# A change to a kernel

A Trainium2 kernel in raw Bass. Each change is traced through the code before it is run; then its result is given, and at the end why.

## The inputs

From the reference program:

~~~python
D_MODEL = 1024
BATCH = 1
SEQ = 256
DEPTH = 1
EPS = 1e-6
GRID_W = 64
D_MIX = D_MODEL
GLA_HEADS = 4
GLA_DK = 64
GLA_DV = 128
GLA_KEY_WIDTH = GLA_HEADS * GLA_DK
GLA_WIDTH = GLA_HEADS * GLA_DV
GLA_GATE_RANK = 16
GLA_GATE_NORM = 16.0
GLA_CHUNK = 64
ATT_HEADS = 8
ATT_KV_HEADS = 2
ATT_HEAD_DIM = 64
ATT_WIDTH = ATT_HEADS * ATT_HEAD_DIM
ATT_KV_WIDTH = ATT_KV_HEADS * ATT_HEAD_DIM
Q_BLOCK = 128
ROPE_THETA = 10000.0
N_GROUPS = 8
EXPERTS_PER_GROUP = 8
N_EXPERTS = N_GROUPS * EXPERTS_PER_GROUP
TOP_K = 2
D_EXPERT = 512
MOE_BLOCK = 128
IN_SIZES = (GLA_KEY_WIDTH, GLA_KEY_WIDTH, GLA_WIDTH, GLA_WIDTH,
            GLA_GATE_RANK, GLA_GATE_RANK,
            ATT_WIDTH, ATT_KV_WIDTH, ATT_KV_WIDTH)
D_IN = 2336
N_MEM = 256
NORM_EPS = 1e-6
NEG_INF = -1e30
MIX_WIDTH = D_MODEL
MOBA_WIDTH = MIX_WIDTH // 2
RET_WIDTH = MIX_WIDTH - MOBA_WIDTH
MOBA_HEAD_DIM = 64
MOBA_HEADS = MOBA_WIDTH // MOBA_HEAD_DIM
MOBA_BLOCK = 256
MOBA_TOPK = 3
MOBA_Q_BLOCK = 32
def setup_inputs(seed=0):
    out = dict(first_inputs(seed))
    for name, value in second_inputs(seed + 1).items():
        if name != "x":
            out[name + "_2"] = value
    return out
def setup_inputs(seed=0):
    import zlib
    import numpy as np
    out = dict(_drawn_inputs(seed))
    spreads = {}
    factors = {'gla_up_fwd_bias': 2.936,
     'gla_out_gain': 3.78,
     'q_norm_gain': 2.859,
     'k_norm_gain': 2.768,
     'b_group': 4.863,
     'b_expert': 5.897,
     'att_out_gain': 4.025,
     'norm2_gain': 2.816}
    for name, (base, spread) in spreads.items():
        noise = np.random.default_rng([zlib.crc32(name.encode()), seed]).standard_normal(out[name].shape)
        drawn = base * np.exp(spread * noise) if base else spread * noise
        out[name] = __import__('jax').numpy.asarray(drawn.astype(out[name].dtype))
    for name, factor in factors.items():
        out[name] = (out[name] * factor).astype(out[name].dtype)
    return out
~~~

## The kernel

This version passes the check below. Parts that the changes do not touch are left out, as marked.

~~~python
from contextlib import ExitStack
import numpy as np
import concourse.bass as bass
from concourse import mybir
F32 = mybir.dt.float32
I32 = mybir.dt.int32
ALU = mybir.AluOpType
ACT = mybir.ActivationFunctionType
AX = mybir.AxisListType
P = 128
SEQ, D = 256, 1024
TT = SEQ // P
KD = D // P
EPS = 1e-6
GLA_H, GLA_DK, GLA_DV, GLA_CHUNK, GLA_RANK = 4, 64, 128, 64, 16
GATE_NORM = 16.0
GQA_H, GQA_KV, HD = 8, 2, 64
# ... lines 18 to 21 left out
C_MQ, C_MK, C_MV, C_RQ, C_RK, C_RV, C_RG = 0, 512, 1024, 1536, 1792, 2048, 2560
IN2_UNITS = [C_MQ, C_MK, C_MV, C_RQ, C_RV, C_RG]
MOBA_GROUPS = [(0, (0, 2, 4, 6)), (0, (1, 3, 5, 7)), (1, (0, 2)), (1, (1, 3)), (1, (4, 6)), (1, (5, 7))]
POST_SLOTS = (2, 3, 4, 5, 0)
# ... lines 26 to 37 left out
RING, SLOT = 6, 4096
# ... lines 39 to 46 left out
PRE_UNITS = 8
FAR = 4096.0
GQA_PAIRS = [(0, 2), (1, 3), (4, 6), (5, 7)]
MOE_UNITS = [(part, q) for q in range(BATCH) for part in ("gate", "up", "down")]
assert len(MOE_UNITS) == 2 * RING
def shape_constants():
# ... lines 53 to 56 left out
    half = GLA_CHUNK // 2
# ... lines 58 to 83 left out
    at, n = {}, 0
    for name, a in cols.items():
        at[name] = (n, n + a.shape[1])
        n += a.shape[1]
    c1 = np.concatenate([np.asarray(a, f) for a in cols.values()], 1)
# ... lines 89 to 110 left out
def build(nc, t_in, consts, out):
    c1_at, c2_at = consts["c1_at"], consts["c2_at"]
    with ExitStack() as ctx:
        def sb(name, cols, dt=F32):
            return ctx.enter_context(nc.sbuf_tensor(name, [P, cols], dt))
        sems, counted = {}, {}
        for signal, stages in (
# ... lines 118 to 120 left out
                ("tp", "n1 mm mix n2 pm mix2 pc pf"),
                ("Ta", "n1 mm mix n2 pm mix2 pc cmix pf"),
                ("Tv", "n1 mm mix n2 pm mix2 pc cmix pf")):
            base = 0
            for group in stages.split():
                names = group.split("+")
# ... lines 127 to 134 stand in the diff
                    counted[f"{stage}_{signal}"] = ("all_" + signal, base, 1)
                    base += n
        for signal in ("sc", "nm", "exp", "scaled", "ptp", "PT", "pv"):
            for stage, base in (("gqa", 0), ("moba", 8), ("cross", 14)):
                counted[f"{stage}_{signal}"] = ("attention_" + signal, base, 1)
        for signal, name in (("gs_mm", "sc"), ("gs_tp", "ptp"), ("gs_act", "exp"), ("gs_dve", "PT")):
            counted[signal] = ("attention_" + name, 22, 1)
        for signal, base in (("gu_mm", 0), ("down_mm", 4), ("down_fin", 8)):
            counted[signal] = ("ffn_mm", base, 1)
        for signal, name, base in (("w1_second", "late_in0", 0), ("w1_third", "late_in1", 0),
# ... lines 145 to 150 stand in the diff
            if stage in ("p1", "silu11", "p7", "p5", "silu384"):
                return at("gs_act", 5 * i + 1 + ("p1", "silu11", "p7", "p5", "silu384").index(stage))
            if stage == "sums":
                return at("gs_dve", max(4 * i - 2, 1))
            return at("gs_dve", {"mult11": 4 * i + 3, "join": 4 * i + 4, "mult384": 4 * i + 5}[stage] - (i == last))
        for signal in ("moe_g", "moe_gu", "moe_d"):
            counted[signal] = (signal, 1, 1)
        def S(name):
            name = counted.get(name, (name,))[0]
            if name not in sems:
                sems[name] = ctx.enter_context(nc.semaphore(name))
            return sems[name]
        def at(name, value):
            _, base, stride = counted.get(name, (name, 0, 1))
            return S(name), base + stride * value
# ... lines 166 to 170 left out
        mix_ = sb("mix", TT * D)
        mix = mix_.rearrange("p (t d) -> p t d", t=TT)
        big = sb("big", 6144)
        aux = sb("aux", 8192)
        c1 = sb("c1", consts["c1"].shape[1])
# ... lines 176 to 190 left out
        bank = [ctx.enter_context(nc.psum_tensor(f"bank{i}", [P, 512], F32)) for i in range(8)]
# ... lines 192 to 257 left out
        proj2 = big[:, :].rearrange("p (t c) -> p t c", t=TT)
# ... lines 259 to 264 left out
        dead = c1_at["cum_f"][0]
# ... lines 266 to 271 left out
        in2_scale = stat[:, 112:114]
        mem_junk = aux[:, 1024:3072].rearrange("p (t d) -> p t d", t=TT)
        att_sq = [mix[:, 0, 0:512], mem_junk[:, 1, 0:512]]
        att_fold = [v[:, 0:P] for v in att_sq]
# ... lines 276 to 281 stand in the diff
        m_probsT = [post_scratch[:, 3072:3584], post_scratch[:, 3584:4096]]
        moba_oT = [proj2[:, t, C_MQ:C_MQ + 512] for t in range(TT)]
        r_qT = aux[:, 2048:2560].rearrange("p (r s) -> p r s", r=2)
        r_kT = aux[:, 2560:3072].rearrange("p (r s) -> p r s", r=2)
        probs2 = aux[:, 3072:3584].rearrange("p (i c) -> p i c", i=2)
        probsT2 = aux[:, 3584:4096].rearrange("p (i c) -> p i c", i=2)
# ... lines 288 to 295 left out
        down_T = 2 * [aux[:, 3072:6144], aux[:, 0:3072]] + [aux[:, 3072:6144], aux[:, 6144:7680]]
# ... lines 297 to 311 left out
                     6: ("out_mm", TT + 1), 7: ("out_mm", TT + 2)}
        G2 = PRE_UNITS + len(MOE_UNITS)
        post = []
# ... lines 315 to 321 stand in the diff
            cols_unit(t_in["w_cq_2"][0], 512 * u, "cq_mm", 2 * u + 2)
        for u in range(2):
            cols_unit(t_in["w_co_2"][0], 512 * u, "co_mm", TT + u + 1)
        for u in range(N_GU):
            w = t_in["w_gate_up_2"][0]
            post.append(((chunks(w)[:, :, GU_COLS * u:GU_COLS * (u + 1)],
                          chunks(w)[:, :, D_FF + GU_COLS * u:D_FF + GU_COLS * (u + 1)]),
                         lambda s: s.rearrange("p (k w c) -> p k w c", k=KD, w=2),
                         *(("gu_mm", 2 * u + 2) if u < GU_FIRST else ("gs_mm", 7 * (u - GU_FIRST) + 7))))
# ... lines 331 to 336 stand in the diff
                    [gs_T[i % 2][:, 1024 * m:1024 * (m + 1)].rearrange("p (k w c) -> p k w c", k=4, w=2) for m in range(3)])
        def gate_up_bank(i, m):
            return bank[(4 * (i + 1) + m) % 7][:, 0:SEQ]
        def gate_up_buffers(i):
            b = (xn_flat[:, 0:1536], aux[:, 6144:7680])[i % 2]
# ... lines 342 to 346 left out
        gs_x = [[xT[:, 4 * j:4 * j + 4, t * P:(t + 1) * P] for j in range(2)] for t in range(TT)]
# ... lines 348 to 358 left out
        def post_slot(u):
            return slot(POST_SLOTS[u % POST_RING])
        def post_wait(eng, u):
            eng.wait_ge(*at(f"w2_in{u % POST_RING}", 32 * (u // POST_RING + 1)))
        block = ctx.enter_context(nc.Block())
        @block.sync
        def _(sp):
            for t in range(TT):
                sp.dma_start(x[:, t, :], x_rows[:, t, :]).then_inc(S(f"x_in{t}"), 16)
            for g, (c, n) in enumerate(IN_UNITS):
                src = chunks(t_in["w_in"][0])[:, :, c:c + n]
                dst = slot(g)[:, 0:KD * n].rearrange("p (k c) -> p k c", k=KD)
                if g == 0:
                    for k, signal in enumerate(FIRST_QUARTERS):
                        sp.dma_start(dst[:, 2 * k:2 * k + 2, :], src[:, 2 * k:2 * k + 2, :]).then_inc(S(signal), 16)
                else:
                    sp.dma_start(dst, src).then_inc(S(f"w1_in{g}"), 16)
# ... lines 376 to 380 left out
            def moe_load(u, expert):
                part, _ = MOE_UNITS[u]
                w = t_in["w_" + part][0, expert].rearrange("e (p k) c -> p (e k c)", p=P)
                sp.dma_start(slot(PRE_UNITS + u), w).then_inc(S(f"moe_in{u % RING}"), 16)
            def last_load(expert):
                w = t_in["w_down"][0, expert].rearrange("e (p k) c -> p (e k c)", p=P)
                dst, h = slot(PRE_UNITS + 2 * RING - 1), SLOT // 2
                sp.dma_start(dst[:, 0:h], w[:, 0:h]).then_inc(S(f"moe_in{RING - 1}"), 16)
                sp.dma_start(dst[:, h:], w[:, h:]).then_inc(S("moe_half"), 16)
            def moe_slot_free(u, done):
                part, q = MOE_UNITS[u - RING]
                n = done + q + 1 if u >= RING else done - BATCH + q + 1
                sp.wait_ge(*at({"gate": "moe_g", "up": "moe_gu", "down": "moe_d"}[part], n))
# ... lines 394 to 396 left out
            def resident(dst, k, n, c, signal):
                sp.dma_start(dst.rearrange("p (k c) -> p k c", k=n), rows[:, k:k + n, c:c + D]).then_inc(S(signal), 16)
# ... lines 399 to 446 left out
            for u, (src, view, signal, value) in enumerate(post):
                if u < POST_RING:
                    part, q = MOE_UNITS[RING + (POST_SLOTS[u] - G2) % RING]
                    sp.wait_ge(S("moe_d" if part == "down" else "moe_gu"), rounds * NE + (q + 2 - BATCH))
                else:
                    sp.wait_ge(*at(post[u - POST_RING][2], post[u - POST_RING][3]))
                dst = view(post_slot(u))
                if isinstance(src, tuple):
                    for w in range(2):
                        sp.dma_start(dst[:, :, w, :], src[w]).then_inc(S(f"w2_in{u % POST_RING}"), 16)
                else:
                    h = src.shape[1] // 2
                    sp.dma_start(dst[:, 0:h, :], src[:, 0:h, :]).then_inc(S(f"w2_in{u % POST_RING}"), 16)
                    sp.dma_start(dst[:, h:, :], src[:, h:, :]).then_inc(S(f"w2_in{u % POST_RING}"), 16)
# ... lines 461 to 465 left out
        def _(pool):
            def load(dst, src, name):
                pool.dma_start(dst, src).then_inc(S(name), 16)
# ... lines 469 to 482 left out
            def rstd(name, n, width, col, ready):
                pool.wait_ge(*at(f"{name}_ss", ready))
                pool.tensor_scalar(stat[:, col:col + n], stat[:, col:col + n], 1.0 / width, EPS, ALU.mult,
                                   ALU.add).then_inc(S("pool_chain"), 1)
# ... lines 487 to 500 left out
                rstd_tile("mm", t, 36)
# ... lines 502 to 529 left out
            for t in range(TT):
                rstd_tile("pm", t, 38)
                pool.wait_ge(*at("pm_rstd", t + 1))
                pool.tensor_tensor(in2_scale[:, t:t + 1], stat[:, 38 + t:39 + t], stat[:, 6 + t:7 + t], ALU.mult
                                   ).then_inc(S("in2_scale"), 1)
# ... lines 535 to 548 left out
            pool.tensor_tensor(stat[:, 117:118], stat[:, 114:115], stat[:, 115:116], ALU.add).then_inc(S("pool_chain"), 1)
            pool.wait_ge(*at("pool_chain", pool_chain[0] + 1))
            pool.tensor_scalar(stat[:, 117:118], stat[:, 117:118], 1.0, EPS, ALU.mult, ALU.add).then_inc(S("pool_chain"), 1)
# ... lines 552 to 557 left out
        def _(pe):
# ... lines 559 to 832 left out
            def gla_out(t):
# ... lines 834 to 836 left out
                for r in range(2):
# ... lines 838 to 844 left out
                    for di, ch in parts:
                        cc = 64 * (ch % 2)
                        n = ch - 1 if di == 0 else 2 - ch
                        for odd in range(2):
                            o = 64 * odd
                            i = pe.matmul(bank[6 + odd][cc:cc + 64, r * P:(r + 1) * P],
                                          decay_exp[o:o + 64, 2 * di + r, t, 1, cc:cc + 64],
                                          state[o:o + 64, 2 * di + r, n, :], start=False, stop=True,
                                          skip_group_check=True)
# ... lines 854 to 924 left out
            with pe.Fori(0, rounds) as c, pe.Fori(0, NB) as b:
# ... lines 926 to 929 left out
                def hidden(part, q, dst, signal):
# ... lines 931 to 939 left out
                    i.then_inc(S(signal), 1)
# ... lines 941 to 990 left out
                for n in range(4):
                    t, half = n // 2, n % 2
                    if n < 2:
                        pe.wait_ge(*at("moe_y_a", it * (2 * BATCH) + 2 * BATCH - 1 + half))
                        pe.wait_ge(*at("moe_y_v", it * (2 * BATCH) + 2 * BATCH - 1 + half))
# ... lines 996 to 1000 left out
            def post_linear(name, T, lhsT, u, g):
                post_wait(pe, g)
                linear(name, T, lhsT, u, unit_of(g))
            def out_linear(name, T, g, next_T):
                for t in range(TT):
                    wait_T(T, t)
                    for u in range(2):
                        if t == 0:
                            post_wait(pe, g + u)
                        product(name, xT, u, t, unit_of(g + u),
                                third=(lambda: transposes(next_T, xn, 0)) if (t, u) == (1, 1) else None)
# ... lines 1012 to 1026 stand in the diff
                            if k == KD - 1:
                                i.then_inc(S("in2_mm"), 1)
                            yield
            in2_steps = in2_products()
            def project2(n):
                for _ in range(n):
# ... lines 1033 to 1039 stand in the diff
                    for j in range(2):
                        for t in range(TT):
                            i = pe.transpose(bank[6 + half][:, j * SEQ + t * P:j * SEQ + (t + 1) * P],
                                             moe_k[:, t, (4 * part + 2 * half + j) * P:(4 * part + 2 * half + j + 1) * P], ident)
                i.then_inc(S("k_tp"), 1)
                project2(steps)
            pe.wait_ge(*at("rope", 1))
            for w, c0 in enumerate((C_MQ, C_MK)):
                for r in range(4):
                    for t in range(TT):
                        i = pe.transpose(bank[2 + 2 * w + r // 2][:, (r % 2) * SEQ + t * P:(r % 2) * SEQ + (t + 1) * P],
# ... lines 1051 to 1057 stand in the diff
                t = MOBA_GROUPS[n][0]
                w = (t + 1) * P
                for j in range(512 // w):
# ... lines 1061 to 1072 left out
                    i = pe.transpose(bank[4][:, c * P:(c + 1) * P], m_probs[:, n % 2, c * P:(c + 1) * P], ident)
                i.then_inc(S("moba_ptp"), 1)
            def moba_values(pair):
# ... lines 1076 to 1082 stand in the diff
                for j in range(len(heads)):
                    for k in range(t + 1):
                        for g in (2 * pair, 2 * pair + 1):
                            h = MOBA_GROUPS[g][1][j]
                            o = 64 * (h % 2)
                            i = pe.matmul(bank[5][o:o + HD, h // 2 * P:(h // 2 + 1) * P], proj2[:, k, C_MV + h * HD:C_MV + (h + 1) * HD],
# ... lines 1089 to 1115 left out
            for n in range(8):
# ... lines 1117 to 1124 left out
                if n == 5:
                    pe.wait_ge(*at("rope", 2))
                    for w, c0 in enumerate((C_RQ, C_RK)):
                        for r in range(2):
                            for t in range(TT):
                                i = pe.transpose(bank[6 + w][:, r * SEQ + t * P:r * SEQ + (t + 1) * P],
                                                 proj2[:, t, c0 + r * P:c0 + (r + 1) * P], ident)
                        i.then_inc(S("r_tp"), 1)
                if n >= 6:
                    ret_scores(n - 6)
# ... lines 1135 to 1141 stand in the diff
                        c = t * P if k == 0 else SEQ
                        i = pe.matmul(bank[6 + t][:, h * P:(h + 1) * P], r_scores[:, h, c:c + P],
                                      proj2[:, k, C_RV + h * P:C_RV + (h + 1) * P], start=(k == 0), stop=(k == t))
                i.then_inc(S("ret_o"), 1)
            project2(6)
# ... lines 1147 to 1153 stand in the diff
                        post_wait(pe, 6 + u)
                    if (t, u) == (0, 1):
                        mix2_transposes(1)
# ... lines 1157 to 1160 left out
            for t in range(TT):
                wait_T("pc", t)
                for u in range(2):
                    if t == 0:
                        post_wait(pe, 8 + u)
                    linear_T("cq", 8 + u, xT, 2 * u, slice(t * P, (t + 1) * P),
                             (lambda: transposes("pc", xn, 1)) if (t, u) == (0, 1) else None, out2_gone if t == 0 else None)
            pe.wait_ge(*at("ck_ev", 4))
# ... lines 1169 to 1180 left out
            for j in range(4):
                if j % 2 == 0:
                    post_wait(pe, 12 + j // 2)
# ... lines 1184 to 1190 left out
            def gate_up_turn(i):
                _, quads, e11 = gate_up_buffers(i)
# ... lines 1193 to 1199 left out
            def gate_up_products(i):
                (b11, b12, b21, b22), (t1, t2, t4) = gate_up_parts(i)
                s1, s2, s3, s4 = gs_S
                def block_product(m, left, right, first):
                    for k in range(4):
                        j = pe.matmul(gate_up_bank(i, m), left[:, k, :], right[:, k, :, :], start=(first and k == 0), stop=(k == 3),
                                      skip_group_check=not first)
                    j.then_inc(S("gs_mm"), 1)
                post_wait(pe, 12 + GU_FIRST + i)
# ... lines 1209 to 1228 left out
            def down_product(n, name, lo=0, hi=2):
                w, (t1, t2, t4), (s1, s2, s3, s4), a = down_parts(n)
                left, right = {"P1": (a[0][0], w[:, 0, :, 0, :]), "P2": (a[0][1], w[:, 1, :, 0, :]), "P3": (s4, w[:, 1, :, 1, :]),
# ... lines 1232 to 1238 left out
            for n in range(4):
                post_wait(pe, G_DOWN + n)
                pe.wait_ge(*at("ff_h", 4 * n + 4))
                pe.wait_ge(*at("down_T", n + 1))
# ... lines 1243 to 1251 left out
            for n in (4, 5):
                post_wait(pe, G_DOWN + n)
                pe.wait_ge(*at("down_T", n + 1))
# ... lines 1255 to 1257 left out
            for part in range(2):
                down_product(4, "P4", part, part + 1)
                down_product(5, "P4", part, part + 1).then_inc(S("down_fin"), 1)
        @block.scalar
        def _(act):
            A = nc.scalar.activation
            act_chain = [0]
            def link(i):
                i.then_inc(S("act_chain"), 1)
                act_chain[0] += 1
                act.wait_ge(*at("act_chain", act_chain[0]))
# ... lines 1269 to 1275 left out
            def evac_T(name, gain=None, dst=xT, tiles=range(TT), b0=(4, 6)):
                for t in tiles:
# ... lines 1278 to 1281 left out
                    else:
                        for k in range(4):
                            i = A(dst[:, k, t * P:(t + 1) * P], src[:, k * P:(k + 1) * P], ACT.Copy,
                                  scale=col_gain[:, gain, k:k + 1])
                    i.then_inc(S(f"{name}_Ta"), 1)
            act.dma_start(c1[:, 0:P + 32], consts["c1"][:, 0:P + 32]).then_inc(S("c1_in"), 16)
# ... lines 1288 to 1296 left out
            for t in range(TT):
                act.wait_ge(*at("n1_tp", t + 1))
                for k in range(4):
                    i = A(xT[:, 4 * t + k, t * P:(t + 1) * P], bank[4 + 3 * t][:, k * P:(k + 1) * P], ACT.Copy,
                          scale=col_gain[:, 0, 4 * t + k:4 * t + k + 1])
                i.then_inc(S("n1_Ta"), 1)
            squares("n1", x, 0, mix, lambda t: act.wait_ge(*at(f"x_in{t}", 16)))
            act.dma_start(c1[:, P + 32:], consts["c1"][:, P + 32:]).then_inc(S("c1_rest"), 16)
            act.wait_ge(*at("n1_rstd", 1))
            def in_evac(u):
                c, n = IN_UNITS[u]
                act.wait_ge(*at("in_mm", 2 * u + 1))
                A(proj[:, 0, c:c + n], bank[0][:, 0:n], ACT.Copy, scale=stat[:, 0:1]).then_inc(S("in_ev0"), 1)
            in_evac(0)
            squares("mm", mem, 36, mem_junk, lambda t: act.wait_ge(*at(f"mem_in{t}", 16)))
# ... lines 1312 to 1328 left out
            for di in range(2):
                for ch in range(2):
# ... lines 1331 to 1336 left out
                    A(key_exp[:, i4, :, :].rearrange("p i t c -> p (i t) c")[:, :, o:o + GLA_CHUNK], b[:, :, 0, :], ACT.Exp,
                      scale=-1.0 / GATE_NORM).then_inc(S("sum_exp"), 1)
            for di in range(2):
                act.wait_ge(*at("rest_mm", di + 1))
                A(key_rest[:, di, :, :].rearrange("p t c -> p (t c)"), bank[6 + di][:, :], ACT.Exp,
                  scale=1.0 / GATE_NORM).then_inc(S("rest_exp"), 1)
# ... lines 1343 to 1346 left out
            for r in range(2):
                A(gqa_qT[:, 2 * r:2 * r + 2, :].rearrange("p r s -> p (r s)"), bank[2 + r][:, :], ACT.Copy,
                  scale=HD ** -0.5).then_inc(S("gqa_T"), 1)
# ... lines 1350 to 1358 left out
            def gla_copies(t):
                act.wait_ge(*at("gla_o", t + 1))
                for odd in range(2):
                    src = bank[6 + odd][:, 0:2 * P].rearrange("p (r d) -> p r d", r=2)
                    for dst, f, name in ((o_gla[:, t, :], ACT.Copy, "gla_oc"), (gate_tmp[:, 1, t, :], ACT.Square, "gla_sq")):
                        A(dst.rearrange("p (r o d) -> p r o d", r=2, o=2)[:, :, odd, :], src, f).then_inc(S(name), 1)
# ... lines 1365 to 1389 left out
            for t in range(TT):
# ... lines 1391 to 1394 left out
                A(xn[:, t, :].rearrange("p (k q) -> p q k", k=KD), x[:, t, :].rearrange("p (q k) -> p q k", k=KD), ACT.Copy,
                  scale=stat[:, 4 + t:5 + t]).then_inc(S("n2_n"), 1)
# ... lines 1397 to 1409 left out
            with act.Fori(0, rounds) as c, act.Fori(0, NB) as b:
                it = c * NB + b
                act.wait_ge(*at("moe_selT_tp", it + 1))
                A(sel_gateT, bank[5][:, 0:SEQ], ACT.Copy).then_inc(S("moe_selT"), 1)
                for q in range(BATCH):
# ... lines 1415 to 1428 left out
                    for m in (0, 2):
                        A(y_batch[TOK * q:TOK * (q + 1), SEQ * m:SEQ * (m + 1)],
                          bank[6 + q % 2][TOK * m:TOK * (m + 1), 0:SEQ], ACT.Copy).then_inc(S("moe_y_a"), 1)
# ... lines 1432 to 1439 left out
            def evac_even(name, n, dst_of, bank_of, scale=1.0):
                for u in range(n):
                    act.wait_ge(*at(f"{name}_mm", 2 * u + 1))
                    A(dst_of(u), bank_of(u), ACT.Copy, scale=scale).then_inc(S(f"{name}_ev0"), 1)
# ... lines 1444 to 1451 stand in the diff
            def moba_exp(n):
                act.wait_ge(*at("moba_nm", n + 1))
                t, heads = MOBA_GROUPS[n]
                w = (t + 1) * P
                for j, h in enumerate(heads):
# ... lines 1457 to 1460 left out
            in2_evac(0)
            for n in range(4):
# ... lines 1463 to 1473 stand in the diff
            for n in range(2, 6):
                moba_exp(n)
            in2_evac(4)
            act.wait_ge(*at("r_tp", 1))
            A(two_chunks(r_qT, 0), bank[6][:, :], ACT.Copy).then_inc(S("r_T"), 1)
            in2_evac(5)
            for t in range(TT):
                act.wait_ge(*at("ret_o", t + 1))
                A(r_square[:, t, :], bank[6 + t][:, :], ACT.Square).then_inc(S("ret_sq"), 1)
# ... lines 1483 to 1489 stand in the diff
                act.wait_ge(*at("mix2_tp", t + 1))
                A(xT[:, 4:6, t * P:(t + 1) * P], bank[4 + 2 * t][:, 0:2 * P].rearrange("p (k s) -> p k s", k=2), ACT.Copy
                  ).then_inc(S("mix2_Ta"), 1)
            def y_half(name, t):
                for u in range(2):
                    act.wait_ge(*at(f"{name}_mm", 2 * u + t + 1 if name == "down" else 2 * t + u + 1))
                    A(y[:, t, 512 * u:512 * (u + 1)], bank_y(name, u, t)[:, :], ACT.Copy).then_inc(S(f"{name}_ev{t}"), 1)
# ... lines 1497 to 1531 left out
            def gate_up_turned(i):
                j = 2 * (GU_FIRST + i)
                act.wait_ge(*at("gs_tp", i + 1))
                A(ffT[:, j:j + 2, :].rearrange("p k s -> p (k s)"), bank[7][:, :], ACT.Copy).then_inc(S("ff_h"), 2)
            act.wait_ge(*at("ff_h", 4))
            for i in range(GU_SEVEN):
# ... lines 1538 to 1541 left out
                A(p1, gate_up_bank(i, 0), ACT.Copy).then_inc(S("gs_act"), 1)
# ... lines 1543 to 1547 left out
                A(p7, gate_up_bank(i, 2), ACT.Copy).then_inc(S("gs_act"), 1)
# ... lines 1549 to 1551 left out
                A(p5, gate_up_bank(i, 3), ACT.Copy).then_inc(S("gs_act"), 1)
# ... lines 1553 to 1555 left out
            A(down_p1, DOWN_BANK["P1"][:, :], ACT.Copy).then_inc(S("down_p1"), 1)
            y_square("down", "of", 56, 0)
            for n, c in enumerate(LAST_PARTS):
                act.wait_ge(*at("down_ev1", n + 1))
                A(xn[:, 1, c], y[:, 1, c], ACT.Square, scale=D ** -0.5, accum_out=stat[:, 114 + n:115 + n]).then_inc(S("last_ss"), 1)
        @block.vector
        def _(dve):
# ... lines 1563 to 1565 left out
            def link(i):
                i.then_inc(S("dve_chain"), 1)
                dve_chain[0] += 1
                dve.wait_ge(*at("dve_chain", dve_chain[0]))
            def scaled(name, src, col, gain=None, dst=xn, signal=None, tiles=range(TT)):
                for t in tiles:
# ... lines 1572 to 1577 left out
                    i.then_inc(S(signal or f"{name}_n"), 1)
# ... lines 1579 to 1623 left out
            for t in range(TT):
                dve.wait_ge(*at("gate_ln", t + 1))
                V.scalar_tensor_tensor(la[:, t, :], bank[6 + t][:, :], 0.0, gate_tmp[:, 0, t, :], ALU.min,
                                       ALU.subtract).then_inc(S("la"), 1)
# ... lines 1628 to 1696 left out
            def att_fold_squares(t):
# ... lines 1698 to 1700 left out
                V.tensor_tensor(q[:, 0, :], q[:, 0, :], q[:, 1, :], ALU.add).then_inc(S("att_folded"), 1)
# ... lines 1702 to 1708 left out
            def gla_squares_sum(t):
                dve.wait_ge(*at("gla_sq", 2 * (t + 1)))
                V.tensor_reduce(stat[:, 8 + 4 * t:12 + 4 * t], gate_tmp[:, 1, t, :].rearrange("p (h d) -> p h d", h=GLA_H),
                                AX.X, ALU.add).then_inc(S("gla_ss"), 1)
# ... lines 1713 to 1831 left out
            V.tensor_tensor(rg[0], lg, over(rs[0], NG), ALU.subtract).then_inc(S("route_d"), 1)
# ... lines 1833 to 1845 left out
            V.tensor_tensor(r8[2], r8[0], over(rs[1], EPG), ALU.subtract).then_inc(S("route_d"), 1)
# ... lines 1847 to 1867 left out
            with dve.Fori(0, rounds) as c:
                with dve.Fori(0, NB) as b:
# ... lines 1870 to 1900 left out
                    for n in range(4):
                        t, half = n // 2, n % 2
                        xs = x[:, t, half * 512:(half + 1) * 512]
                        dve.wait_ge(*at("moe_cmb", it * 4 + n + 1))
                        V.tensor_tensor(xs, xs, bank[n][:, :], ALU.add).then_inc(S("moe_xadd"), 1)
                V.memset(first_round, 0.0)
                V.tensor_scalar(slots_now, slots_now, float(TOK), None, ALU.add).then_inc(S("moe_round"), 1)
# ... lines 1908 to 1911 left out
            def evac_odd(name, n, dst_of, bank_of, scale=None):
                for u in range(n):
                    dve.wait_ge(*at(f"{name}_mm", 2 * u + 2))
                    if scale is None:
                        i = V.tensor_copy(dst_of(u), bank_of(u))
                    else:
                        i = V.tensor_scalar(dst_of(u), bank_of(u), scale, None, ALU.mult)
                    i.then_inc(S(f"{name}_ev1"), 1)
            def two_chunks(dst, j):
# ... lines 1921 to 1928 stand in the diff
                                ).then_inc(S("in2_ev1"), 1)
            dve.wait_ge(*at("c2_in", 16))
            def rope(c0, nh, hw, name):
                v = proj2[:, :, c0:c0 + nh * HD].rearrange("p t (h d) -> p t h d", d=HD)
                lo, hi = v[:, :, :, 0:hw], v[:, :, :, hw:2 * hw]
                cos, sin = (C2(f"{name}_{f}").rearrange("p (t d) -> p t d", t=TT).unsqueeze(2)
# ... lines 1935 to 1940 left out
                V.tensor_tensor(hi, tmp[2], tmp[3], ALU.add).then_inc(S("rope"), 1)
# ... lines 1942 to 1974 left out
            W = SEQ + P
            def ret_decay(h):
                dve.wait_ge(*at("ret_sc", h + 1))
# ... lines 1978 to 1993 stand in the diff
            moba_max(2)
            moba_PT(1)
# ... lines 1996 to 1999 left out
            in2_evac(3)
            moba_scale(3)
            moba_max(4)
            moba_PT(3)
# ... lines 2004 to 2011 stand in the diff
            dve.wait_ge(*at("r_tp", 2))
            V.tensor_copy(two_chunks(r_kT, 0), bank[7][:, :]).then_inc(S("r_T"), 1)
# ... lines 2014 to 2020 left out
            for t in range(TT):
                dve.wait_ge(*at("ret_sq", t + 1))
                V.tensor_reduce(stat[:, 40 + RET_H * t:40 + RET_H * (t + 1)],
                                r_square[:, t, :].rearrange("p (h d) -> p h d", h=RET_H), AX.X, ALU.add).then_inc(S("ret_ss"), 1)
# ... lines 2025 to 2045 left out
            def add_normed(of, col, signal, t, parts=1):
                dve.wait_ge(*at(f"{of}_rstd", t + 1))
                for n in range(parts):
                    c = slice(n * D // parts, (n + 1) * D // parts)
                    V.scalar_tensor_tensor(x[:, t, c], y_gained[:, c], stat[:, col + t:col + t + 1], x[:, t, c],
                                           ALU.mult, ALU.add).then_inc(S(signal), 1)
# ... lines 2052 to 2097 left out
            def down_sums(n):
                w, (t1, t2, t4), _, _ = down_parts(n)
                post_wait(dve, G_DOWN + n)
# ... lines 2101 to 2104 left out
                b11, b12, b21, b22 = w[:, 0, :, 0, :], w[:, 0, :, 1, :], w[:, 1, :, 0, :], w[:, 1, :, 1, :]
# ... lines 2106 to 2108 left out
                V.tensor_tensor(t4, b21, t2, ALU.subtract).then_inc(S("down_T"), 1)
            def gate_up_sums(i, part):
                (b11, b12, b21, b22), (t1, t2, t4) = gate_up_parts(i)
                if part == 0:
                    post_wait(dve, 12 + GU_FIRST + i)
# ... lines 2114 to 2120 left out
                else:
                    V.tensor_tensor(t4, b21, t2, ALU.subtract).then_inc(S("gs_dve"), 1)
# ... lines 2123 to 2125 left out
            s1, s2, s3, s4 = gs_S
# ... lines 2127 to 2140 left out
            for i in range(GU_SEVEN):
                (p1, p7, p5), quads, e11 = gate_up_buffers(i)
                c12, c21, c22 = (quads[:, m, :, :].rearrange("p w c -> p (w c)") for m in range(3))
# ... lines 2144 to 2169 left out
                V.tensor_tensor(c12, p1, gate_up_bank(i, 3), ALU.add).then_inc(S("gs_dve"), 1)
# ... lines 2171 to 2176 left out
            def down_join(dst, a, b, ready, signal=None):
                dve.wait_ge(*at("down_fin", ready))
                i = V.tensor_tensor(dst, a, b, ALU.add)
                if signal:
                    i.then_inc(S(signal), 1)
# ... lines 2182 to 2207 left out
def kernel(**inputs):
# ... lines 2209 to 2211 left out
    arrays, t_in = {}, {}
# ... lines 2213 to 2216 left out
        t_in[name] = dram(f"in_{name}_dram", np.ascontiguousarray(inputs[name]))
    c1, c1_at, c2, c2_at, mask = shape_constants()
# ... lines 2219 to 2224 left out
~~~

## The check

Each version is built for the chip and then run in the instruction-level simulator with its race detector on. The run must end, and the outputs must be finite and agree with the reference within bounds. A version can fail by a data race, a semaphore race, a deadlock, NaN or inf, wrong values, a read of memory that it has not written, or a refusal by the build. The simulator fills memory that was never written with NaN and refuses most reads of bytes that still belong to an earlier tile.

## Change 1, to the kernel above

~~~diff
--- before.py
+++ after.py
@@ -127,8 +127,8 @@
                 for i, stage in enumerate(names):
                     counted[f"{stage}_{signal}"] = ("all_" + signal, base + i + 1 - len(names), len(names))
                 base += (1 if group == "gqa" else TT) * len(names)
-        for signal, counts in (("mm", (10, 4, 12, 4, 4, 4)), ("ev0", (5, 2, 6, 2, 2, 2)),
-                               ("ev1", (5, 2, 6, 2, 2, 2))):
+        for signal, counts in (("mm", (10, 4, 22, 4, 4, 4)), ("ev0", (5, 2, 8, 2, 2, 2)),
+                               ("ev1", (5, 2, 14, 2, 2, 2))):
             base = 0
             for stage, n in zip("in out in2 out2 cq co".split(), counts):
                 if (stage, signal) != ("out", "ev0"):
@@ -145,6 +145,13 @@
                                    ("w2_in3", "late_in0", 16), ("w2_in4", "late_in1", 16)):
             counted[signal] = (name, base, 1)
         FIRST_QUARTERS = ("w1_first", "w1_second", "w1_third", "w1_in0")
+        counted["in2_T"], counted["down_T"] = ("down_T", 0, 1), ("down_T", 2, 1)
+        IN2_MM = (0, 2, 9, 16, 18, 20, 22)
+        IN2_EV = ((0, 1, 3, 5, 6, 7, 8), (0, 1, 6, 11, 12, 13, 14))
+        def in2_ready(eng, t, n):
+            eng.wait_ge(*at(f"in2_ev{t}", IN2_EV[t][n]))
+            if t == 0 and n >= 2:
+                eng.wait_ge(*at("in2_ev1", IN2_EV[1][min(n, 3)]))
         counted["k_tp"], counted["att_sq"] = ("att_sum", TT, 1), ("gqa_sq", TT, 1)
         def gs_at(stage, i):
             last = GU_SEVEN - 1
@@ -276,6 +283,9 @@
         att_inv = stat[:, 118:120]
         memT = c2[:, :].rearrange("p (k s) -> p k s", k=KD)
         post_scratch = slot(POST_SCRATCH)
+        in2_S = [aux[:, 2048 + 512 * m:2560 + 512 * m].rearrange("p (k s) -> p k s", k=4) for m in range(4)]
+        in2_T = {1: [post_scratch[:, 1024 * m:1024 * (m + 1)] for m in range(3)],
+                 2: [mix_[:, 0:1024], mix_[:, 1024:2048], c1[:, dead:dead + D]]}
         m_qT = post_scratch[:, 0:1024].rearrange("p (r s) -> p r s", r=4)
         m_kT = post_scratch[:, 1024:2048].rearrange("p (r s) -> p r s", r=4)
         m_probs = post_scratch[:, 2048:3072].rearrange("p (i c) -> p i c", i=2)
@@ -315,7 +325,7 @@
         def cols_unit(w, c, signal, value):
             post.append((chunks(w)[:, :, c:c + 512], lambda s: s.rearrange("p (k c) -> p k c", k=KD), signal, value))
         for u, c in enumerate(IN2_UNITS):
-            cols_unit(t_in["w_in_2"][0], c, "in2_mm", 2 * u + 2)
+            cols_unit(t_in["w_in_2"][0], c, "in2_mm", IN2_MM[u + 1])
         for u in range(2):
             cols_unit(t_in["w_out_2"][0], 512 * u, "out2_mm", TT + u + 1)
         for u in range(2):
@@ -331,6 +341,10 @@
         for n, kn in enumerate(DOWN_UNITS):
             post.append((chunks(t_in["w_down_2"][0])[:, 4 * n:4 * n + kn, :],
                          lambda s, m=kn: s[:, 0:m * D].rearrange("p (k c) -> p k c", k=m), "down_mm", n + 1))
+        def in2_parts(u):
+            w = post_slot(u).rearrange("p (j k n c) -> p j k n c", j=2, k=4, n=2)
+            return ([w[:, j, :, n, :] for j in range(2) for n in range(2)],
+                    [v.rearrange("p (k c) -> p k c", k=4) for v in in2_T[u]])
         def gate_up_parts(i):
             w = post_slot(12 + GU_FIRST + i).rearrange("p (j k w n c) -> p j k w n c", j=2, k=4, w=2, n=2)
             return ([w[:, j, :, :, n, :] for j in range(2) for n in range(2)],
@@ -1012,15 +1026,48 @@
             for t in range(TT):
                 pe.wait_ge(S("moe_xadd"), rounds * (4 * NB) + 2 + 2 * t)
                 transposes("pm", x, t, 4 + 2 * t)
+            def in2_seven(u):
+                (b11, b12, b21, b22), (t1, t2, t4) = in2_parts(u)
+                s1, s2, s3, s4 = in2_S
+                x00, x01, _, x11 = [gs_x[t][j] for t in range(TT) for j in range(2)]
+                def block_product(b, half, left, right, first=True):
+                    for k in range(4):
+                        i = pe.matmul(bank[b][:, half * SEQ:(half + 1) * SEQ], left[:, k, :], right[:, k, :], start=(first and k == 0),
+                                      stop=(k == 3), skip_group_check=not first)
+                        if k == 3:
+                            i.then_inc(S("in2_mm"), 1)
+                        if k % 2 == 1:
+                            yield
+                if u == 1:
+                    pe.wait_ge(*at("in2_ev0", 1))
+                yield from block_product(0, 0, x00, b11)
+                if u == 1:
+                    pe.wait_ge(*at("in2_ev1", 1))
+                pe.wait_ge(*at("in2_T", u))
+                yield from block_product(1, 0, s2, t2)
+                pe.wait_ge(*at("in2_ev0", IN2_EV[0][u] + 1))
+                yield from block_product(0, 0, x01, b21, False)
+                yield from block_product(0, 1, s1, t1)
+                yield from block_product(1, 1, s3, b12)
+                pe.wait_ge(*at("in2_ev1", IN2_EV[1][u] + 2))
+                yield from block_product(0, 1, s4, b22, False)
+                pe.wait_ge(*at("in2_ev1", IN2_EV[1][u] + 3))
+                yield from block_product(1, 1, x11, t4, False)
             def in2_products():
                 for u in range(6):
                     post_wait(pe, u)
+                    if u in in2_T:
+                        yield from in2_seven(u)
+                        continue
                     w = unit_of(u)
                     for t in range(TT):
                         if u == 0:
                             wait_T("pm", t)
+                        elif u == 3:
+                            pe.wait_ge(*at("in2_ev0", IN2_EV[0][3]))
+                            pe.wait_ge(*at("in2_ev1", IN2_EV[1][3] - 1 + t))
                         else:
-                            pe.wait_ge(*at(f"in2_ev{t}", u))
+                            pe.wait_ge(*at(f"in2_ev{t}", IN2_EV[t][u]))
                         for k in range(KD):
                             i = pe.matmul(bank[t][:, :], xT[:, k, t * P:(t + 1) * P], w[:, k, :], start=(k == 0),
                                           stop=(k == KD - 1))
@@ -1033,7 +1080,7 @@
                     next(in2_steps)
             project2(16)
             pe.wait_ge(S("moe_v_ev"), rounds * NB + 1)
-            for part, steps in enumerate((11, 11)):
+            for part, steps in enumerate((11, 9)):
                 if part == 1:
                     pe.wait_ge(*at("ck_ev", 2))
                 for half in range(2):
@@ -1051,7 +1098,7 @@
                                          proj2[:, t, c0 + r * P:c0 + (r + 1) * P], ident)
                     if r % 2 == 1:
                         i.then_inc(S("m_tp"), 1)
-            project2(6)
+            project2(4)
             def moba_scores(n):
                 if n >= 2:
                     pe.wait_ge(*at("moba_nm", n))
@@ -1076,7 +1123,7 @@
                 pe.wait_ge(*at("moba_PT", 2 * pair + 2))
                 if pair == 0:
                     for t in range(TT):
-                        pe.wait_ge(*at(f"in2_ev{t}", 3))
+                        in2_ready(pe, t, 3)
                 if pair == 1:
                     pe.wait_ge(*at("moba_o", 1))
                 t, heads = MOBA_GROUPS[2 * pair]
@@ -1135,7 +1182,7 @@
             project2(4)
             pe.wait_ge(*at("ret_decayed", RET_H))
             for t in range(TT):
-                pe.wait_ge(*at(f"in2_ev{t}", 5))
+                in2_ready(pe, t, 5)
             for t in range(TT):
                 for h in range(RET_H):
                     for k in range(t + 1):
@@ -1147,7 +1194,7 @@
             mix2_transposes(0)
             project2(2)
             for t in range(TT):
-                pe.wait_ge(*at(f"in2_ev{t}", 6))
+                in2_ready(pe, t, 6)
                 pe.wait_ge(*at("moba_o", t + 1))
                 for u in range(2):
                     if t == 0:
@@ -1444,8 +1491,16 @@
             def two_chunks(dst, j):
                 return dst[:, 2 * j:2 * j + 2, :].rearrange("p k s -> p (k s)")
             squares("pm", x, 38, mix, lambda t: act.wait_ge(*at("x_final", t + 1)))
+            def in2_seven(u):
+                c, r = IN2_UNITS[u], [in2_scale[:, t:t + 1] for t in range(TT)]
+                act.wait_ge(*at("in2_scale", 2))
+                act.wait_ge(*at("in2_mm", IN2_MM[u] + 1))
+                A(proj2[:, 0, c + SEQ:c + 2 * SEQ], bank[0][:, 0:SEQ], ACT.Copy, scale=r[0])
+                A(proj2[:, 1, c:c + SEQ], bank[0][:, 0:SEQ], ACT.Copy, scale=r[1]).then_inc(S("in2_ev0"), 1)
+                act.wait_ge(*at("in2_mm", IN2_MM[u] + 3))
+                A(proj2[:, 0, c:c + SEQ], bank[0][:, 0:SEQ], ACT.Copy, scale=r[0]).then_inc(S("in2_ev0"), 1)
             def in2_evac(u):
-                act.wait_ge(*at("in2_mm", 2 * u + 1))
+                act.wait_ge(*at("in2_mm", IN2_MM[u] + 1))
                 if u == 0:
                     act.wait_ge(*at("in2_scale", 1))
                 A(proj2[:, 0, IN2_UNITS[u]:IN2_UNITS[u] + 512], bank[0][:, :], ACT.Copy, scale=in2_scale[:, 0:1]).then_inc(S("in2_ev0"), 1)
@@ -1463,11 +1518,12 @@
                 act.wait_ge(*at("k_tp", 1 + n // 2))
                 A(c_kT[:, 2 * n:2 * n + 2, :].rearrange("p k s -> p (k s)"), bank[6 + n % 2][:, :], ACT.Copy
                   ).then_inc(S("ck_ev"), 1)
-            in2_evac(1)
+                if n == 1:
+                    in2_seven(1)
+            in2_seven(2)
             for r in range(2):
                 act.wait_ge(*at("m_tp", r + 1))
                 A(two_chunks(m_qT, r), bank[2 + r][:, :], ACT.Copy, scale=HD ** -0.5).then_inc(S("m_T"), 1)
-            in2_evac(2)
             moba_exp(0)
             moba_exp(1)
             in2_evac(3)
@@ -1483,7 +1539,7 @@
                 A(ret_o[:, t, :], bank[6 + t][:, :], ACT.Copy).then_inc(S("ret_oc"), 1)
             act.wait_ge(*at("rope", 2))
             def gate(t):
-                act.wait_ge(*at(f"in2_ev{t}", 6))
+                in2_ready(act, t, 6)
                 A(ret_g[:, t, :], proj2[:, t, C_RG:C_RG + 512], ACT.Silu).then_inc(S("rg_silu"), 1)
             for t in range(TT):
                 gate(t)
@@ -1921,8 +1977,48 @@
                 return dst[:, 2 * j:2 * j + 2, :].rearrange("p k s -> p (k s)")
             evac_T("pm", 1)
             scaled("fin", x, 6, row_gain[:, 1, :], x, "x_final")
+            def in2_sums(u):
+                (b11, b12, b21, b22), (t1, t2, t4) = in2_parts(u)
+                post_wait(dve, u)
+                link(V.tensor_tensor(t1, b12, b11, ALU.subtract))
+                link(V.tensor_tensor(t2, b22, t1, ALU.subtract))
+                V.tensor_tensor(b12, b22, b12, ALU.subtract)
+                V.tensor_tensor(t4, b21, t2, ALU.subtract).then_inc(S("in2_T"), 1)
+            def in2_seven(u, part):
+                c, r = IN2_UNITS[u], [in2_scale[:, t:t + 1] for t in range(TT)]
+                c12, c21, c22 = proj2[:, 0, c + SEQ:c + 2 * SEQ], proj2[:, 1, c:c + SEQ], proj2[:, 1, c + SEQ:c + 2 * SEQ]
+                def joined(dst, b, half, s, a):
+                    return V.scalar_tensor_tensor(dst, bank[b][:, half * SEQ:(half + 1) * SEQ], s, a, ALU.mult, ALU.add)
+                if part == "P6":
+                    dve.wait_ge(*at("in2_mm", IN2_MM[u] + 2))
+                    dve.wait_ge(*at("in2_ev0", IN2_EV[0][u] + 1))
+                    joined(c12, 1, 0, r[0], c12)
+                    joined(c21, 1, 0, r[1], c21).then_inc(S("in2_ev1"), 1)
+                elif part == "P5":
+                    dve.wait_ge(*at("in2_mm", IN2_MM[u] + 4))
+                    dve.wait_ge(*at("in2_ev1", IN2_EV[1][u] + 1))
+                    joined(c22, 0, 1, r[1], c21).then_inc(S("in2_ev1"), 1)
+                elif part == "P7":
+                    dve.wait_ge(*at("in2_mm", IN2_MM[u] + 5))
+                    dve.wait_ge(*at("in2_ev1", IN2_EV[1][u] + 2))
+                    joined(c22, 1, 1, r[1], c22).then_inc(S("in2_ev1"), 1)
+                elif part == "P3":
+                    dve.wait_ge(*at("in2_mm", IN2_MM[u] + 6))
+                    joined(c12, 0, 1, r[0], c12).then_inc(S("in2_ev1"), 1)
+                else:
+                    dve.wait_ge(*at("in2_mm", IN2_MM[u] + 7))
+                    joined(c21, 1, 1, r[1], c21).then_inc(S("in2_ev1"), 1)
+            for t in range(TT):
+                dve.wait_ge(*at("pm_Ta", t + 1))
+                dve.wait_ge(*at("pm_Tv", t + 1))
+            s1, s2, s3, s4 = in2_S
+            V.tensor_tensor(s3, gs_x[0][0], gs_x[1][0], ALU.subtract)
+            link(V.tensor_tensor(s1, gs_x[1][0], gs_x[1][1], ALU.add))
+            link(V.tensor_tensor(s2, s1, gs_x[0][0], ALU.subtract))
+            V.tensor_tensor(s4, gs_x[0][1], s2, ALU.subtract)
+            in2_sums(1)
             def in2_evac(u):
-                dve.wait_ge(*at("in2_mm", 2 * u + 2))
+                dve.wait_ge(*at("in2_mm", IN2_MM[u] + 2))
                 if u == 0:
                     dve.wait_ge(*at("in2_scale", 2))
                 V.tensor_scalar(proj2[:, 1, IN2_UNITS[u]:IN2_UNITS[u] + 512], bank[1][:, :], in2_scale[:, 1:2], None, ALU.mult
@@ -1978,16 +2074,23 @@
                 V.tensor_tensor(r_scores[:, h, :], bank[6 + h % 2][:, 0:W], C2("decay", h * W, (h + 1) * W), ALU.mult
                                 ).then_inc(S("ret_decayed"), 1)
             in2_evac(0)
-            in2_evac(1)
-            dve.wait_ge(*at("in2_ev0", 2))
-            dve.wait_ge(*at("in2_ev1", 2))
+            dve.wait_ge(*at("pm_ss", TT))
+            in2_sums(2)
+            for part in ("P6", "P5", "P7", "P3", "P4"):
+                in2_seven(1, part)
+            for t in range(TT):
+                in2_ready(dve, t, 2)
             rope(C_MQ, 2 * MOBA_H, 8, "moba")
+            in2_seven(2, "P6")
             for r in range(2):
                 dve.wait_ge(*at("m_tp", 3 + r))
                 V.tensor_copy(two_chunks(m_kT, r), bank[4 + r][:, :]).then_inc(S("m_T"), 1)
+            in2_seven(2, "P5")
+            in2_seven(2, "P7")
             moba_max(0)
-            in2_evac(2)
+            in2_seven(2, "P3")
             moba_max(1)
+            in2_seven(2, "P4")
             moba_scale(0)
             moba_scale(1)
             moba_PT(0)
@@ -2004,8 +2107,8 @@
             moba_max(5)
             moba_scale(4)
             dve.wait_ge(*at("rope", 1))
-            dve.wait_ge(*at("in2_ev0", 4))
-            dve.wait_ge(*at("in2_ev1", 4))
+            for t in range(TT):
+                in2_ready(dve, t, 4)
             rope(C_RQ, 2 * RET_H, 32, "ret")
             moba_PT(4)
             moba_scale(5)
~~~

### Trace

**Step 1. Hunks, in order.**
- Counts: `in2_mm` 12→22, `in2_ev0` 6→8, `in2_ev1` 6→14.
- `in2_T` shares semaphore `down_T` (base 0, `down_T` moved to base 2). Tables `IN2_MM`, `IN2_EV` and helper `in2_ready` are new.
- Views: `in2_S` = aux 2048:4096. `in2_T[1]` = post_scratch 0:3072. `in2_T[2]` = mix_ 0:2048 plus c1 dead:dead+1024.
- Weight reload values use `IN2_MM[u + 1]`. `in2_parts` splits `post_slot(u)` into four blocks.
- PE: `in2_seven` runs on banks 0 and 1 for units 1 and 2. `project2` counts change 11→9 and 6→4.
- PE and ACT readers use `in2_ready`.
- ACT: `in2_seven(1)` follows ck_ev 2, and it and `in2_seven(2)` replace the old evacuations of units 1 and 2.
- DVE: sums S and T, then five joins per unit interleaved with rope, moba and copies.

**Step 2. Counts.** Unit 0 gives 2 mm, units 1 and 2 give 7 each, and units 3 to 5 give 2 each: 2, 9, 16, 18, 20, 22. ACT gives 1, 2, 2, 1, 1, 1, so ev0 is 1, 3, 5, 6, 7, 8. DVE gives 1, 5, 5, 1, 1, 1, so ev1 is 1, 6, 11, 12, 13, 14. All match the tables. DVE posts `in2_T` twice, which matches the base of 2 for `down_T`.

**Step 3. Algebra.** s1=x10+x11, s2=s1-x00, s3=x00-x10, s4=x01-s2; t1=b12-b11, t2=b22-t1, b12 becomes b22-b12, t4=b21-t2. These are the Winograd terms with t4 negated.
- C11 = P1+P2, accumulated in bank 0 half 0.
- c12 = P1+P6, then += the bank 0 half 1 total P5+P3.
- c22 = c21(P1+P6)+P5, then += P7.
- c21 += the bank 1 half 1 total P7+P4.

Row scales are r[0] for row block 0 and r[1] for row block 1. The values are right.

**Step 4. has_written bits.** Does any start clear an open group? P5 starts in bank 0 after P2 has closed half 0. P7 starts in bank 1 after P6 has closed. P3 and P4 follow P5 and P7 with no start in between in their bank, so their bits are set and they add. The Trainium skill's PSUM page gives the whole-bank clear, and no partial sum is open when one occurs.

**Step 5. Operands of the sums.** DVE waits `pm_Ta` and `pm_Tv` before reading xT. s1 is linked before s2, and s2 before s4. `in2_sums` does `post_wait(dve, u)`, links t1 and t2, and posts `in2_T` on the last operation. PE reads only b11 before `pe.wait_ge(*at("in2_T", u))`, and b11 is not rewritten. The slot reload waits for mm 9 or 16, after all reads.

**Step 6. Scratch.** post_scratch is overwritten by m_qT only after `m_tp`. That follows PE's `rope` wait, and rope follows `in2_ready(dve, t, 2)`, so unit 1 is finished. mix_ is last written by `squares("pm", ...)`, and `dve.wait_ge(*at("pm_ss", TT))` stands before `in2_sums(2)`. aux 2048:3072 is reused at `r_tp`, behind rope 2 and unit 3. The users of `dead` and of rope's `tmp` are left out, so nothing is claimed there.

**Step 7. Steps and deadlock.** The generator yields 16+14+14+48 = 92. project2(16) covers unit 0. Part 0's 11 steps are P1, P6, P2, P5, P7 and half of P3. P2 needs ev0 2, which ACT posts after ck_ev 2, and the copies that post ck_ev 2 wait for k_tp 1. Part 1's 9 steps are 3 of unit 1 and 6 of unit 2 (P1, P6, P2). Unit 2's P2 needs ev0 4, which ACT reaches after ck_ev 4 via k_tp 2, posted before these steps. rope 1 needs only unit 1. Then project2(4) runs P5 and P7, whose joins DVE makes before moba_max(0). No cycle shows in the printed lines.

**Step 8. Banks within unit 1.** P1 waits ev0 1, and P6 waits ev1 1. P2 waits ev0 2, so ACT's two P1 reads are done. P2 then raises mm 5, which releases ACT's read of bank 0 half 0 for C11. PE goes on at once with `block_product(0, 1, s1, t1)` into the same bank 0, all partitions. Nothing holds it for ev0 3. The bytes differ but the bank and quadrants are the same, and the PSUM page calls that a collision. Bank 1 is alike: P7 is written while DVE may be reading P6 after mm 3, and no ev1 2 wait precedes P7. Whether the detector works by bank or by bytes is not certain from this alone.

**Step 9. Unit 1 to unit 2, same bytes.** Unit 2 starts with `yield from block_product(0, 0, x00, b11)`, whose waits stand under `if u == 1:`. It writes bank 0 columns 0:256. The last reader of those columns is ACT's `A(proj2[:, 0, c:c + SEQ], bank[0][:, 0:SEQ], ...)`, posting ev0 3. What could order them indirectly?
- PE's last waits in unit 1 are ev1 3 and ev1 4.
- DVE's joins behind those wait mm 3, mm 5 and mm 6 of PE, ev0 ≥ 2, and ev1. None needs ev0 3.
- `ck_ev` 2 is posted by ACT before its `in2_seven(1)`, so it does not cover that read.
- `post_wait(pe, 2)` is a DMA count tied to MoE. k_tp is PE's own.
- The first ev0 wait in unit 2 is for 3+1 = 4, after P1 and P6 are issued.

So the ACT read and the PE write of identical PSUM bytes are unordered. DVE's P3 read of bank 0 (ev1 5) is also not awaited before this write.

**Step 10. Unit 2 to unit 3.** Here `pe.wait_ge(*at("in2_ev0", IN2_EV[0][3]))` waits 5, and ev1 waits are 10 for bank 0 and 11 for bank 1. P3's join posts 10 and P4's posts 11, so this boundary is closed. It shows which waits unit 2's entry lacks.

**Step 11. Weighing.** Algebra, counts and weight buffers hold. The finding met first is the lack of order on bank 0: ACT's C11 read against PE's P5 in the same bank, and then, on the same bytes, against P1 of unit 2. Timing may let the read finish first and give right values, but the order is absent on every schedule, so a race detector is expected to report it. The forecast is a data race.

Verdict before the run: it fails with a data race (chance of passing: 10 in 100).

### Result

The version failed with a data race.

~~~text
PsumBankConflict: PSUM bank conflict (core 0): DVE READ(bank1) and the earlier PE WRITE(bank1) both use PSUM bank 1, partitions 0-31, and nothing orders them: the earlier instruction is PE instruction #6477 and engine DVE is only synchronized with PE instructions through #6467.
Prior Instruction I-1712 :  PE Matmult out=[dt.float32@bank1_set+256:[[512, 128], [1, 256]]] in=[dt.float32@ring_set+13056:[[24576, 128], [1, 256]], dt.float32@aux_set+3200:[[8192, 128], [1, 128]]] start_tensor_calc=False stop_tensor_calc=False tile_size=(128, 128) tile_position=(0, 0) 
Current Instruction I-4039 : DVE TensorScalarPtr wait:S[all_ev0]>=7 out=[dt.float32@big_set+768:[[6144, 128], [1, 256]]] in=[dt.float32@bank1_set:[[512, 128], [1, 256]], dt.float32@stat_set+112:[[128, 128], [1, 1]], dt.float32@big_set+768:[[6144, 128], [1, 256]]] op0=AluOpType.mult reverse0=False op1=AluOpType.add reverse1=False apply_transpose=False is_tensor_scalar_addr=False is_scalar_tensor_tensor=True is_tensor_tensor_scan=False negate_second_output=False 
~~~

## Trying a fix

Step 8 found this: on bank 1, P7 (`s3`, `b12`; columns 256:512, PE #6477) can meet the P6 join's read, and DVE is synchronized only through #6467, P6's last matmul. Steps 8 and 9 also name the missing bank 0 waits; unit 2's P6 lacks one too.

~~~diff
--- before.py
+++ after.py
@@ -1039,14 +1039,16 @@
                         if k % 2 == 1:
                             yield
-                if u == 1:
-                    pe.wait_ge(*at("in2_ev0", 1))
+                pe.wait_ge(*at("in2_ev0", IN2_EV[0][u]))
+                if u == 2:
+                    pe.wait_ge(*at("in2_ev1", IN2_EV[1][u] - 1))
                 yield from block_product(0, 0, x00, b11)
-                if u == 1:
-                    pe.wait_ge(*at("in2_ev1", 1))
+                pe.wait_ge(*at("in2_ev1", IN2_EV[1][u]))
                 pe.wait_ge(*at("in2_T", u))
                 yield from block_product(1, 0, s2, t2)
                 pe.wait_ge(*at("in2_ev0", IN2_EV[0][u] + 1))
                 yield from block_product(0, 0, x01, b21, False)
+                pe.wait_ge(*at("in2_ev0", IN2_EV[0][u] + 2))
                 yield from block_product(0, 1, s1, t1)
+                pe.wait_ge(*at("in2_ev1", IN2_EV[1][u] + 1))
                 yield from block_product(1, 1, s3, b12)
                 pe.wait_ge(*at("in2_ev1", IN2_EV[1][u] + 2))
~~~

Each write to bank 0 or 1 now follows every earlier read of that bank: P5 after C11's read, P7 after P6's joins, unit 2's P1 after ev0 3 and ev1 5, its P6 after ev1 6. Waiting before P5 also parts ACT's C11 read from DVE's P5 read. No count changes. Each awaited join needs only products issued earlier, so no cycle shows. The remaining risk is scratch reuse in left-out lines, such as rope's `tmp` and `dead`. Chance of passing: 77 in 100.

The patched version passed the check.

The run passes with all the added waits together; it proves none of them alone and was not made on a chip. The patch cures the fault with waits where each bank has readers to clear, keeping the seven products in two banks. Given up is the overlap of P5 with C11's copy, of P7 with the P6 joins, and of unit 2's P1 and P6 with unit 1's last reads of their banks. "Each awaited join needs only products issued earlier" is too narrow: on DVE, `in2_sums(2)` with its `post_wait` precedes unit 1's joins.

## Why change 1 failed

By the Trainium skill's PSUM page, two engines in one bank and quadrant at once raise `PSUM_COLLISION`, whatever the columns, and colliding reads return wrong data. On a chip this happens whenever the accesses overlap.

Before the change each product filled a whole bank with one reader, and the wait for `in2_ev{t}` to reach `u` held unit `u`'s write to bank `t` until unit `u - 1` had been read.

The trace in hindsight. Step 8 decided it with its "Bank 1 is alike" sentence, though step 11 put bank 0 first.

- Step 8 "after mm 3": unit 1's P6 join waits in2_mm 4.
- Step 9 "wait mm 3, mm 5 and mm 6": the P6, P5 and P7 joins of unit 1 wait 4, 6 and 7.
- Step 7 "rope 1 needs only unit 1": on DVE, `c2_in`, `pm_ss` and unit 2's `post_wait` in `in2_sums(2)` also precede it.

The failing run settles step 8's doubt: the detector reports different columns of one bank. Step 9's fault at unit 2's entry was never reported by itself; the patched version closes it with the waits for `in2_ev0` 3 and in2_ev1 5. Step 6 left the users of `dead` and `tmp` open, and the passing run reports no fault there.

To carry over. When a change puts two matmul groups into different columns of one PSUM bank and the same quadrants, check that the writes of the second group and every other engine's read of the first are ordered one way or the other, since the conflict goes by bank and quadrant.
